# A change to a kernel

A Trainium2 kernel in Tile. Each change is traced through the code before it is run; then its result is given, and at the end why.

## The reference

~~~python
import jax, jax.numpy as jnp
from jax import lax
import numpy as np
D_MODEL = 2048
BATCH = 1
SEQ = 512
DEPTH = 1
CHUNK = 64
N_MIXERS = 2
EPS = 1e-6
SSM_EXPAND = 2
D_INNER = SSM_EXPAND * D_MODEL
SSM_HEADDIM = 64
SSM_HEADS = D_INNER // SSM_HEADDIM
SSM_GROUPS = 8
SSM_HEADS_PER_GROUP = SSM_HEADS // SSM_GROUPS
SSM_STATE = 128
SSM_CONV = 4
SSD_CHUNK = CHUNK
CONV_DIM = D_INNER + 2 * SSM_GROUPS * SSM_STATE
SSM_IN = D_INNER + CONV_DIM + SSM_HEADS
DT_MIN = 1e-3
DT_MAX = 1e-1
POOL_EXPAND = 2
D_POOL = POOL_EXPAND * D_MODEL
POOL_WINDOWS = (2, 4, 8, 16)
POOL_GROUPS = len(POOL_WINDOWS)
POOL_GROUP_DIM = D_POOL // POOL_GROUPS
kernel_name = "hybrid_ssd_multiscale_pool_trunk"
def rmsnorm(x, g):
    xf = x.astype(jnp.float32)
    y = xf * lax.rsqrt(jnp.mean(xf * xf, axis=-1, keepdims=True) + EPS)
    return (y * g.astype(jnp.float32)).astype(x.dtype)
def causal_depthwise_conv(x, w, b):
    k_taps = w.shape[0]
    length = x.shape[1]
    xp = jnp.pad(x, ((0, 0), (k_taps - 1, 0), (0, 0)))
    y = b
    for k in range(k_taps):
        y = y + xp[:, k:k + length] * w[k]
    return y
def ssd_chunked_scan(xdt, a_dt, bm, cm):
    bsz, length, g, r, p = xdt.shape
    n = bm.shape[-1]
    n_chunks = length // SSD_CHUNK
    def to_chunks(t):
        t = t.reshape((bsz, n_chunks, SSD_CHUNK) + t.shape[2:])
        return jnp.moveaxis(t, 1, 0)
    mask = jnp.tril(jnp.ones((SSD_CHUNK, SSD_CHUNK), dtype=bool))[None, :, :, None, None]
    def step(state, inp):
        xc, ac, bc, cc = inp
        cs = jnp.cumsum(ac, axis=1)
        seg = cs[:, :, None] - cs[:, None, :]
        decay = jnp.exp(jnp.where(mask, seg, -jnp.inf))
        cb = jnp.einsum("blgn,bsgn->blsg", cc, bc)
        y_diag = jnp.einsum("blsg,blsgr,bsgrp->blgrp", cb, decay, xc)
        y_off = jnp.einsum("blgn,bgrpn,blgr->blgrp", cc, state, jnp.exp(cs))
        last = cs[:, -1]
        w_in = jnp.exp(last[:, None] - cs)
        new_state = state * jnp.exp(last)[..., None, None] + jnp.einsum(
            "bsgn,bsgr,bsgrp->bgrpn", bc, w_in, xc)
        return new_state, y_diag + y_off
    state0 = jnp.zeros((bsz, g, r, p, n), jnp.float32)
    _, ys = lax.scan(step, state0, (to_chunks(xdt), to_chunks(a_dt), to_chunks(bm), to_chunks(cm)))
    return jnp.moveaxis(ys, 0, 1).reshape(bsz, length, g, r, p)
def ssm_mixer(h, w_in, conv_w, conv_b, dt_bias, a_log, d_skip, norm_g, w_out):
    bsz, length, _ = h.shape
    g, r, p, n = SSM_GROUPS, SSM_HEADS_PER_GROUP, SSM_HEADDIM, SSM_STATE
    proj = h @ w_in
    z = proj[..., :D_INNER]
    xbc = proj[..., D_INNER:D_INNER + CONV_DIM]
    dt = proj[..., D_INNER + CONV_DIM:]
    xbc = jax.nn.silu(causal_depthwise_conv(xbc, conv_w, conv_b)).astype(jnp.float32)
    xs = xbc[..., :D_INNER].reshape(bsz, length, g, r, p)
    bm = xbc[..., D_INNER:D_INNER + g * n].reshape(bsz, length, g, n)
    cm = xbc[..., D_INNER + g * n:].reshape(bsz, length, g, n)
    dt = jax.nn.softplus(dt.astype(jnp.float32) + dt_bias.astype(jnp.float32))
    dt = dt.reshape(bsz, length, g, r)
    a = -jnp.exp(a_log.astype(jnp.float32)).reshape(g, r)
    y = ssd_chunked_scan(xs * dt[..., None], dt * a, bm, cm)
    y = y + d_skip.astype(jnp.float32).reshape(g, r, 1) * xs
    y = y.reshape(bsz, length, D_INNER) * jax.nn.silu(z.astype(jnp.float32))
    y = rmsnorm(y, norm_g)
    return y.astype(h.dtype) @ w_out
def pool_mixer(h, w_in, w_group, scale, w_out):
    bsz, length, _ = h.shape
    proj = h @ w_in
    u = proj[..., :D_POOL].astype(jnp.float32).reshape(bsz, length, POOL_GROUPS, POOL_GROUP_DIM)
    gate = proj[..., D_POOL:].astype(jnp.float32)
    cs = jnp.cumsum(u, axis=1)
    pos = jnp.arange(1, length + 1, dtype=jnp.int32)
    means = []
    for gi, win in enumerate(POOL_WINDOWS):
        c = cs[:, :, gi]
        shifted = jnp.pad(c, ((0, 0), (win, 0), (0, 0)))[:, :length]
        cnt = jnp.minimum(pos, win).astype(jnp.float32)[None, :, None]
        means.append((c - shifted) / cnt)
    mixed = jnp.stack(means, axis=2) - u
    mixed = jnp.einsum("blgc,gcd->blgd", mixed, w_group.astype(jnp.float32))
    mixed = mixed.reshape(bsz, length, D_POOL) * scale.astype(jnp.float32)
    y = mixed * jax.nn.silu(gate)
    return y.astype(h.dtype) @ w_out
def setup_inputs(seed: int = 0) -> dict:
    key = jax.random.key(seed)
    ks = jax.random.split(key, 20)
    n_a = (DEPTH + N_MIXERS - 1) // N_MIXERS
    n_b = DEPTH // N_MIXERS
    f32 = jnp.float32
    x = jax.random.normal(ks[0], (BATCH, SEQ, D_MODEL), f32)
    ln_g = 1.0 + 0.05 * jax.random.normal(ks[1], (DEPTH, D_MODEL), f32)
    final_g = 1.0 + 0.05 * jax.random.normal(ks[2], (D_MODEL,), f32)
    ssm_w_in = jax.random.normal(ks[3], (n_a, D_MODEL, SSM_IN), f32) * D_MODEL ** -0.5
    ssm_conv_w = jax.random.normal(ks[4], (n_a, SSM_CONV, CONV_DIM), f32) * SSM_CONV ** -0.5
    ssm_conv_b = 0.01 * jax.random.normal(ks[5], (n_a, CONV_DIM), f32)
    u_dt = jax.random.uniform(ks[6], (n_a, SSM_HEADS), f32)
    dt0 = jnp.exp(u_dt * (np.log(DT_MAX) - np.log(DT_MIN)) + np.log(DT_MIN))
    ssm_dt_bias = dt0 + jnp.log(-jnp.expm1(-dt0))
    ssm_a_log = jnp.log(jax.random.uniform(ks[7], (n_a, SSM_HEADS), f32, 1.0, 16.0))
    ssm_d = 1.0 + 0.1 * jax.random.normal(ks[8], (n_a, SSM_HEADS), f32)
    ssm_norm_g = 1.0 + 0.05 * jax.random.normal(ks[9], (n_a, D_INNER), f32)
    ssm_w_out = jax.random.normal(ks[10], (n_a, D_INNER, D_MODEL), f32) * D_INNER ** -0.5
    pool_w_in = jax.random.normal(ks[11], (n_b, D_MODEL, 2 * D_POOL), f32) * D_MODEL ** -0.5
    pool_w_group = jax.random.normal(ks[12], (n_b, POOL_GROUPS, POOL_GROUP_DIM, POOL_GROUP_DIM), f32) * POOL_GROUP_DIM ** -0.5
    pool_scale = 1.0 + 0.1 * jax.random.normal(ks[13], (n_b, D_POOL), f32)
    pool_w_out = jax.random.normal(ks[14], (n_b, D_POOL, D_MODEL), f32) * D_POOL ** -0.5
    return {"x": x, "ln_g": ln_g, "final_g": final_g,
            "ssm_w_in": ssm_w_in, "ssm_conv_w": ssm_conv_w, "ssm_conv_b": ssm_conv_b,
            "ssm_dt_bias": ssm_dt_bias, "ssm_a_log": ssm_a_log, "ssm_d": ssm_d,
            "ssm_norm_g": ssm_norm_g, "ssm_w_out": ssm_w_out,
            "pool_w_in": pool_w_in, "pool_w_group": pool_w_group,
            "pool_scale": pool_scale, "pool_w_out": pool_w_out}
def reference(x, ln_g, final_g, ssm_w_in, ssm_conv_w, ssm_conv_b, ssm_dt_bias, ssm_a_log,
              ssm_d, ssm_norm_g, ssm_w_out, pool_w_in, pool_w_group, pool_scale, pool_w_out):
    for i in range(DEPTH):
        j = i // N_MIXERS
        hn = rmsnorm(x, ln_g[i])
        if i % N_MIXERS == 0:
            x = x + ssm_mixer(hn, ssm_w_in[j], ssm_conv_w[j], ssm_conv_b[j], ssm_dt_bias[j],
                              ssm_a_log[j], ssm_d[j], ssm_norm_g[j], ssm_w_out[j])
        else:
            x = x + pool_mixer(hn, pool_w_in[j], pool_w_group[j], pool_scale[j], pool_w_out[j])
    return rmsnorm(x, final_g)
_drawn_inputs = setup_inputs
def setup_inputs(seed=0):
    import zlib
    import numpy as np
    out = dict(_drawn_inputs(seed))
    spreads = {}
    factors = {'ssm_conv_b': 5.767}
    for name, (base, spread) in spreads.items():
        noise = np.random.default_rng([zlib.crc32(name.encode()), seed]).standard_normal(out[name].shape)
        drawn = base * np.exp(spread * noise) if base else spread * noise
        out[name] = __import__('jax').numpy.asarray(drawn.astype(out[name].dtype))
    for name, factor in factors.items():
        out[name] = (out[name] * factor).astype(out[name].dtype)
    return out
~~~

## The kernel

This version passes the check below.

~~~python
from contextlib import ExitStack
import numpy as np
import concourse.bass as bass
import concourse.tile as tile
from concourse import mybir
from concourse._compat import with_exitstack
from concourse.masks import make_identity
F32 = mybir.dt.float32
F32R = mybir.dt.float32r
AF = mybir.ActivationFunctionType
ALU = mybir.AluOpType
MANUAL = {mybir.EngineType.PE, mybir.EngineType.SP}
P = 128
L = 512
DM = 2048
KT = DM // P
DI = 4096
G = 8
H = 64
HD = 64
NC = L // P
UPG = 4
NU = G * UPG
EPS = 1e-6
@with_exitstack
def mamba_layer(ctx: ExitStack, tc: tile.TileContext, d: dict, out: bass.AP):
    nc = tc.nc
    V, S, T, Q = nc.vector, nc.scalar, nc.tensor, nc.gpsimd
    sl = slice(None)
    ctx.enter_context(tc.manual_schedule(engines=MANUAL))
    const = ctx.enter_context(tc.tile_pool(name="const", bufs=1))
    wp = ctx.enter_context(tc.tile_pool(name="wp", bufs=3))
    yp0 = ctx.enter_context(tc.tile_pool(name="yp0", bufs=2))
    dram = ctx.enter_context(tc.tile_pool(name="dram", bufs=1, space=bass.MemoryType.DRAM))
    def psum(name, bufs):
        return tc.tile_pool(name=name, bufs=bufs, space=bass.MemoryType.PSUM)
    ps_mm = ctx.enter_context(psum("ps_mm", 2))
    ph1 = ExitStack()
    sp = ph1.enter_context(tc.tile_pool(name="ssd", bufs=1))
    phx = ExitStack()
    xp = phx.enter_context(tc.tile_pool(name="xhat", bufs=1, side="right"))
    ps_tr = ph1.enter_context(psum("ps_tr", 2))
    ps_yd = ph1.enter_context(psum("ps_yd", 1))
    ps_yo = ph1.enter_context(psum("ps_yo", 1))
    ps_st = ph1.enter_context(psum("ps_st", 1))
    lng = const.tile([P, KT], F32, name="lng")
    S.dma_start(lng, d["lng"])
    one = const.tile([P, 1], F32, name="one")
    V.memset(one, 1.0)
    S.activation(one, one, AF.Identity)
    par = const.tile([P, 48 * 5 + 2 * NU], F32, name="par")
    convw = par[:, 0:192].rearrange("p (t k) -> p t k", k=4)
    convb = par[:, 192:240]
    dskip = par[:, 240:240 + NU]
    ng = par[:, 240 + NU:240 + 2 * NU]
    dab = const.tile([P, 2 * H], F32, name="dab")
    dtb, expa = dab[:, 0:H], dab[:, H:2 * H]
    def load_piece(src, shape, parts=1):
        raw = wp.tile(shape, F32, name="raw", bufs=2)
        n = shape[1] // parts
        for i in range(parts):
            nc.sync.dma_start(raw[:, i * n:(i + 1) * n, :], src[:, i * n:(i + 1) * n, :])
        return raw
    def split_piece(raw, shape, parts=1):
        hi = wp.tile(shape, F32R, name="hi")
        lo = wp.tile(shape, F32R, name="lo")
        n = shape[1] // parts
        for i in range(parts):
            c = slice(i * n, (i + 1) * n)
            S.copy(out=hi[:, c, :], in_=raw[:, c, :])
            V.tensor_tensor(out=lo[:, c, :], in0=raw[:, c, :], in1=hi[:, c, :], op=ALU.subtract)
        return hi, lo
    def rsqrt_small(dst, ssq, pool, n, width, tag, bufs=1):
        v = pool.tile([P, width], F32, name=f"{tag}_v", bufs=bufs)
        V.tensor_scalar(out=v, in0=ssq, scalar1=1.0 / n, scalar2=EPS, op0=ALU.mult, op1=ALU.add)
        r = pool.tile([P, width], F32, name=f"{tag}_r", bufs=bufs)
        S.activation(r, v, AF.Sqrt)
        V.reciprocal(r, r)
        t = pool.tile([P, width], F32, name=f"{tag}_t", bufs=bufs)
        V.tensor_tensor(out=t, in0=r, in1=r, op=ALU.mult)
        V.tensor_tensor(out=t, in0=t, in1=v, op=ALU.mult)
        V.tensor_scalar(out=t, in0=t, scalar1=-0.5, scalar2=1.5, op0=ALU.mult, op1=ALU.add)
        V.tensor_tensor(out=dst, in0=r, in1=t, op=ALU.mult)
    yscr = [dram.tile([P, UPG, L], F32, name=f"yscr{g}") for g in range(G)]
    cscr = dram.tile([H, L], F32, name="cscr")
    escr = dram.tile([H, 2 * P], F32, name="escr")
    seq = [("B", 0), ("C", 0)]
    for u in range(NU):
        if u % UPG == UPG - 1 and u + 1 < NU:
            seq += [("B", (u + 1) // UPG), ("C", (u + 1) // UPG)]
        seq += [("x", u), ("z", u)]
    tile_of = {"z": 0, "x": 32, "B": 64, "C": 72}
    at = {s: i for i, s in enumerate(seq)}
    WSH = [P, 8, P]
    OSH = [P, 2, L]
    NP = 2 * len(seq)
    pieces = {}
    def w_src(n):
        kind, i = seq[n // 2]
        return d["wi"][tile_of[kind] + i, :, (n % 2) * 8:(n % 2) * 8 + 8, :]
    def get_piece(n):
        if n in pieces:
            return
        if n < NP:
            pieces[n] = split_piece(load_piece(w_src(n), WSH), WSH)
        else:
            kb, s, k2 = (n - NP) // 8, (n - NP) // 2 % 4, n % 2
            if kb < G - 1:
                pieces[n] = split_piece(load_piece(d["wo"][kb, s, :, 2 * k2:2 * k2 + 2, :], OSH), OSH)
    xh = [xp.tile([P, L], F32R, name=f"xh{k}") for k in range(KT)]
    xl = [xp.tile([P, L], F32R, name=f"xl{k}") for k in range(KT)]
    xr2 = [sp.tile([P, L + 3], F32, name=f"xr{i}") for i in range(2)]
    xbuf = [("csb", 2, 0), ("csb", 2, 0), ("m", 1, 0), ("msh", 1, 0), ("msl", 1, 0)]
    def load_x(k2):
        name, bufs, _ = xbuf[k2 % 5]
        raw = sp.tile([P, 2, L], F32, name=name, bufs=bufs)
        n = 2 if k2 else 1
        for j in range(0, 2, n):
            nc.sync.dma_start(raw[:, j:j + n, :], d["xT"][:, 2 * k2 + j:2 * k2 + j + n, :])
        return raw
    def split_x(k2, raw):
        for j in range(2):
            k = 2 * k2 + j
            S.activation(xh[k], raw[:, j, :], AF.Identity, scale=lng[:, k:k + 1])
            V.scalar_tensor_tensor(out=xl[k], in0=raw[:, j, :], scalar=lng[:, k:k + 1],
                                   in1=xh[k].bitcast(F32), op0=ALU.mult, op1=ALU.subtract)
    sx = const.tile([P, L], F32, name="sx")
    def square_x(k2, raw):
        S.activation(raw, raw, AF.Square)
        for j in range(2):
            if k2 + j == 0:
                V.tensor_copy(out=sx, in_=raw[:, 0, :])
            else:
                V.tensor_tensor(out=sx, in0=sx, in1=raw[:, j, :], op=ALU.add)
    def mm_k(ps, w, k8, k):
        hi, lo = w
        T.matmul(ps, hi[:, k8, :], xh[k], start=k == 0, stop=False)
        T.matmul(ps, hi[:, k8, :], xl[k], start=False, stop=False)
        T.matmul(ps, lo[:, k8, :], xh[k], start=False, stop=k == KT - 1)
    ps_bc = ps_yd.tile([P, 2, L], F32, name="yd")
    w0, raws, xraw = {}, {}, {}
    def bc_raw(t, half):
        raws[t, half] = wp.tile(WSH, F32, name="raw", bufs=2)
        w0[t, half] = (wp.tile(WSH, F32R, name="hi"), wp.tile(WSH, F32R, name="lo"))
    def bc_load(t, half, c):
        nc.sync.dma_start(raws[t, half][:, c, :], w_src(2 * t + half)[:, c, :])
    def bc_split(t, half, c):
        raw, (hi, lo) = raws[t, half], w0[t, half]
        S.copy(out=hi[:, c, :], in_=raw[:, c, :])
        V.tensor_tensor(out=lo[:, c, :], in0=raw[:, c, :], in1=hi[:, c, :], op=ALU.subtract)
    q0, q1 = slice(0, 4), slice(4, 8)
    for t in range(2):
        bc_raw(t, 0)
    bc_load(0, 0, q0)
    xraw[0] = load_x(0)
    bc_load(1, 0, q0)
    xraw[1] = load_x(1)
    bc_load(0, 0, q1)
    bc_load(1, 0, q1)
    xraw[2] = load_x(2)
    for k in range(KT):
        if k == 0:
            bc_split(0, 0, q0)
            split_x(0, xraw[0])
            bc_split(1, 0, q0)
        elif k % 2 == 0:
            split_x(k // 2, xraw[k // 2])
        if k % 2 == 0:
            square_x(k // 2, xraw.pop(k // 2))
        if k == 2:
            for t in range(2):
                bc_split(t, 0, q1)
            xraw[3] = load_x(3)
        if k == 4:
            for t in range(2):
                bc_raw(t, 1)
                bc_load(t, 1, sl)
                if t == 0:
                    xraw[4] = load_x(4)
            xraw[5] = load_x(5)
        if k == 6:
            for t in range(2):
                bc_split(t, 1, q0)
            xraw[6] = load_x(6)
            xraw[7] = load_x(7)
        if k == 8:
            for t in range(2):
                bc_split(t, 1, q1)
        if k == 10:
            nc.sync.dma_start(par, d["par"])
            get_piece(4)
            nc.sync.dma_start(dab, d["dab"].partition_broadcast(P))
        if k == 12:
            get_piece(5)
        for t in range(2):
            mm_k(ps_bc[:, t, :], w0[t, k // 8], k % 8, k)
    ident = const.tile([P, P], F32, name="ident")
    make_identity(nc, ident)
    mask = const.tile([P, 3, P], F32, name="mask")
    Q.memset(mask, 1.0)
    for i in (0, 2):
        Q.affine_select(out=mask[:, i, :], in_=mask[:, i, :], compare_op=ALU.is_ge, fill=0.0, base=0,
                        pattern=[[1, P]], channel_multiplier=-1)
    tri = mask[:, 0, :]
    ones = const.tile([P, P], F32, name="ones")
    Q.memset(ones, 1.0)
    for x in xr2:
        Q.memset(x[:, 0:3], 0.0)
    rtok = const.tile([P, NC], F32, name="rtok")
    rbc = const.tile([P, L], F32, name="rbc")
    def x_norm():
        pssq = ps_tr.tile([P, L], F32, name="tr")
        for c in range(NC):
            T.matmul(pssq[:, c:c + 1], sx[:, c * P:(c + 1) * P], ones[:, 0:1], start=True, stop=True)
        rsqrt_small(rtok, pssq[:, 0:NC], const, DM, NC, "rx")
        diag = sp.tile([P, NC, P], F32, name="xs", bufs=2)
        for c in range(NC):
            V.tensor_scalar(out=diag[:, c, :], in0=ident, scalar1=rtok[:, c:c + 1], scalar2=None, op0=ALU.mult)
        def rest():
            prb = ps_tr.tile([P, L], F32, name="tr")
            for c in range(NC):
                T.matmul(prb[:, c * P:(c + 1) * P], ones, diag[:, c, :], start=True, stop=True)
            V.tensor_copy(out=rbc, in_=prb)
        return rest
    dt = const.tile([P, NC, H], F32, name="dt")
    cs = const.tile([P, NC, H], F32, name="cs")
    wl = const.tile([P, NC, H], F32, name="wl")
    win = const.tile([P, 2, H], F32, name="win")
    dts = {}
    def dt_load():
        wd = load_piece(d["wdt"], [P, KT, HD])
        wa = [sp.tile([P, KT // 2, P], F32R, name=n) for n in ("msh", "msl")]
        for i in range(2):
            c = slice(i * 8, i * 8 + 8)
            S.copy(out=wa[i][:, :, 0:H], in_=wd[:, c, :])
            V.tensor_tensor(out=wa[i][:, :, H:P], in0=wd[:, c, :], in1=wa[i][:, :, 0:H], op=ALU.subtract)
        dts["w"] = wa
    def dt_mm():
        ps = ps_tr.tile([P, L], F32, name="tr")
        for k in range(KT):
            w = dts["w"][k // 8][:, k % 8, :]
            T.matmul(ps, w, xh[k], start=k == 0, stop=False)
            T.matmul(ps, w, xl[k], start=False, stop=k == KT - 1)
        dr = sp.tile([P, L], F32, name="xs", bufs=2)
        V.tensor_tensor(out=dr, in0=ps, in1=rbc, op=ALU.mult)
        dts["r"] = dr
    def dt_softplus():
        pt = ps_tr.tile([P, NC, P], F32, name="tr")
        for c in range(NC):
            T.transpose(pt[:, c, :], dts["r"][:, c * P:(c + 1) * P], ident)
        t0 = sp.tile([P, NC, H], F32, name="z", bufs=2)
        t1 = sp.tile([P, NC, H], F32, name="y", bufs=2)
        t2 = sp.tile([P, NC, H], F32, name="z", bufs=2)
        V.tensor_tensor(out=t0, in0=pt[:, :, 0:H], in1=dtb.unsqueeze(1).to_broadcast([P, NC, H]), op=ALU.add)
        V.tensor_tensor(out=t0, in0=pt[:, :, H:P], in1=t0, op=ALU.add)
        V.scalar_tensor_tensor(out=t1, in0=t0, scalar=-1.0, in1=t0, op0=ALU.mult, op1=ALU.max)
        S.activation(t1, t1, AF.Exp, scale=-1.0)
        V.tensor_scalar(out=t2, in0=t1, scalar1=2.0, scalar2=None, op0=ALU.add)
        V.reciprocal(t2, t2)
        V.tensor_tensor(out=t1, in0=t1, in1=t2, op=ALU.mult)
        V.tensor_tensor(out=t2, in0=t1, in1=t1, op=ALU.mult)
        q = sp.tile([P, NC, H], F32, name="y", bufs=2)
        V.tensor_scalar(out=q, in0=t2, scalar1=1.0 / 17, scalar2=None, op0=ALU.mult)
        for n in (15, 13, 11, 9, 7, 5, 3):
            V.scalar_tensor_tensor(out=q, in0=q, scalar=1.0 / n, in1=t2, op0=ALU.add, op1=ALU.mult)
        V.scalar_tensor_tensor(out=q, in0=q, scalar=1.0, in1=t1, op0=ALU.add, op1=ALU.mult)
        V.tensor_scalar(out=t0, in0=t0, scalar1=0.0, scalar2=None, op0=ALU.max)
        V.scalar_tensor_tensor(out=dt, in0=q, scalar=2.0, in1=t0, op0=ALU.mult, op1=ALU.add)
        S.activation(expa, expa, AF.Exp)
        V.scalar_tensor_tensor(out=t1, in0=dt, scalar=-1.0, in1=expa.unsqueeze(1).to_broadcast([P, NC, H]),
                               op0=ALU.mult, op1=ALU.mult)
        dts["a"] = t1
    def dt_sums():
        pc = ps_tr.tile([P, NC, H], F32, name="tr")
        T.matmul(pc, tri, dts["a"], start=True, stop=True)
        V.tensor_copy(out=cs, in_=pc)
        pl = ps_tr.tile([P, NC, H], F32, name="tr")
        T.matmul(pl, ones, dts["a"], start=True, stop=True)
        V.tensor_tensor(out=wl, in0=pl, in1=cs, op=ALU.subtract)
        V.tensor_tensor(out=win[:, 0, :], in0=pl[:, 1, :], in1=wl[:, 0, :], op=ALU.add)
        V.tensor_copy(out=win[:, 1, :], in_=wl[:, 1, :])
        S.activation(win, win, AF.Exp)
    def dt_spread():
        pct = ps_tr.tile([H, NC, P], F32, name="tr")
        for c in range(NC):
            T.transpose(pct[:, c, :], cs[:, c, :], ident)
        cst = sp.tile([H, NC, P], F32, name="z", bufs=2)
        V.tensor_copy(out=cst, in_=pct)
        nc.sync.dma_start(cscr, cst.rearrange("h c l -> h (c l)"))
        ec = sp.tile([H, 2, P], F32, name="y", bufs=2)
        S.activation(ec[:, 0, :], cst[:, 2, :], AF.Exp)
        S.activation(ec[:, 1, :], cst[:, 3, :], AF.Exp, bias=cst[:, 2, P - 1:P])
        nc.sync.dma_start(escr, ec.rearrange("h c l -> h (c l)"))
    nconv = [0]
    def conv_silu(ps, t, name, bufs):
        xr = xr2[nconv[0] % 2]
        nconv[0] += 1
        V.tensor_tensor(out=xr[:, 3:L + 3], in0=ps, in1=rbc, op=ALU.mult)
        ca = sp.tile([P, L], F32, name=name, bufs=bufs)
        V.tensor_scalar(out=ca, in0=xr[:, 3:L + 3], scalar1=convw[:, t, 3:4], scalar2=convb[:, t:t + 1],
                        op0=ALU.mult, op1=ALU.add)
        for k in range(3):
            V.scalar_tensor_tensor(out=ca, in0=xr[:, k:k + L], scalar=convw[:, t, k:k + 1], in1=ca,
                                   op0=ALU.mult, op1=ALU.add)
        S.activation(ca, ca, AF.Silu)
        return ca
    def split(src, shape, name, bufs=1):
        hi = sp.tile(shape, F32R, name=name + "h", bufs=bufs)
        lo = sp.tile(shape, F32R, name=name + "l", bufs=bufs)
        S.copy(out=hi, in_=src)
        V.tensor_tensor(out=lo, in0=src, in1=hi, op=ALU.subtract)
        return hi, lo
    def mm3(o, a, b, sa, sb):
        T.matmul(o, a[0][sa], b[0][sb], start=True, stop=False)
        T.matmul(o, a[0][sa], b[1][sb], start=False, stop=False)
        T.matmul(o, a[1][sa], b[0][sb], start=False, stop=True)
    gr = [dict() for _ in range(G)]
    un = [dict() for _ in range(NU)]
    def g_b(g, ps):
        gr[g]["Bs"] = conv_silu(ps, 32 + g, "bc", 2)
        gr[g]["B"] = split(gr[g]["Bs"], [P, L], "bs")
    def g_bt(g):
        pbt = ps_tr.tile([P, 2, P], F32, name="tr")
        for c in range(2):
            T.transpose(pbt[:, c, :], gr[g]["Bs"][:, c * P:(c + 1) * P], ident)
        gr[g]["Bt"] = split(pbt, [P, 2, P], "bt", 2)
    def g_c(g, ps):
        gr[g]["C"] = split(conv_silu(ps, 40 + g, "bc", 2), [P, L], "cst", 2)
    def g_cb(g):
        cbm = sp.tile([P, 2, 3, P], F32, name="cbm")
        for i in range(2):
            pcb = ps_tr.tile([P, 3, P], F32, name="tr")
            s0 = slice(i * 2 * P, i * 2 * P + P)
            s1 = slice(i * 2 * P + P, (i + 1) * 2 * P)
            l2 = slice(i * 2 * P, (i + 1) * 2 * P)
            mm3(pcb[:, 0:2, :], gr[g]["B"], gr[g]["C"], (sl, s0), (sl, l2))
            mm3(pcb[:, 2, :], gr[g]["B"], gr[g]["C"], (sl, s1), (sl, s1))
            V.tensor_tensor(out=cbm[:, i], in0=pcb, in1=mask, op=ALU.mult)
        gr[g]["cbm"] = cbm
    def u_load(u):
        csb = sp.tile([P, 2, L], F32, name="csb", bufs=2)
        nc.sync.dma_start(csb, cscr[2 * u:2 * u + 2, :].partition_broadcast(P))
        ecs = sp.tile([P, 2 * P], F32, name="ecs", bufs=3)
        for hh in range(2):
            nc.sync.dma_start(ecs[hh * HD:hh * HD + HD, :], escr[2 * u + hh, :].partition_broadcast(HD))
        un[u]["csb"], un[u]["ecs"] = csb, ecs
    def u_decay(u):
        csb, h0, cbm = un[u]["csb"], 2 * u, gr[u // UPG]["cbm"]
        m = sp.tile([P, 2, 6 * P], F32, name="m")
        ma = m[:, :, 0:4 * P].rearrange("p c (h l) -> p c h l", h=2)
        mb = m[:, :, 4 * P:6 * P].rearrange("p c (h l) -> p c h l", h=2)
        for i in range(2):
            for hh in range(2):
                h = h0 + hh
                la = csb[:, hh, i * 2 * P:i * 2 * P + P]
                lb = csb[:, hh, i * 2 * P + P:(i + 1) * 2 * P]
                V.tensor_scalar(out=ma[:, i, hh, 0:P], in0=la, scalar1=cs[:, 2 * i, h:h + 1], scalar2=0.0,
                                op0=ALU.subtract, op1=ALU.min)
                V.tensor_scalar(out=ma[:, i, hh, P:2 * P], in0=lb, scalar1=wl[:, 2 * i, h:h + 1], scalar2=0.0,
                                op0=ALU.add, op1=ALU.min)
                V.tensor_scalar(out=mb[:, i, hh, :], in0=lb, scalar1=cs[:, 2 * i + 1, h:h + 1], scalar2=0.0,
                                op0=ALU.subtract, op1=ALU.min)
        S.activation(m, m, AF.Exp)
        for i in range(2):
            V.tensor_tensor(out=ma[:, i], in0=ma[:, i], op=ALU.mult,
                            in1=cbm[:, i, 0:2, :].rearrange("p b l -> p (b l)").unsqueeze(1).to_broadcast([P, 2, 2 * P]))
            V.tensor_tensor(out=mb[:, i], in0=mb[:, i], op=ALU.mult,
                            in1=cbm[:, i, 2, :].unsqueeze(1).to_broadcast([P, 2, P]))
        un[u]["ms"] = split(m, [P, 2, 6 * P], "ms")
    def u_x(u, ps):
        un[u]["xs"] = conv_silu(ps, u, "xs", 2)
    def u_xt(u):
        xs, h0 = un[u]["xs"], 2 * u
        pt = ps_tr.tile([P, NC, 2, HD], F32, name="tr")
        for c in range(NC):
            T.transpose(pt[:, c], xs[:, c * P:(c + 1) * P], ident)
        xd = sp.tile([P, NC, 2, HD], F32, name="xd")
        V.tensor_tensor(out=xd, in0=pt, in1=dt[:, :, h0:h0 + 2].unsqueeze(3).to_broadcast([P, NC, 2, HD]),
                        op=ALU.mult)
        xw = sp.tile([P, 2, 2, HD], F32, name="xw")
        V.tensor_tensor(out=xw, in0=xd[:, 0:2],
                        in1=win[:, :, h0:h0 + 2].unsqueeze(3).to_broadcast([P, 2, 2, HD]), op=ALU.mult)
        un[u]["xws"] = split(xw, [P, 2, 2, HD], "xws")
        un[u]["xdt"] = split(xd, [P, NC, 2, HD], "xdt")
    def u_state(u):
        pst = ps_st.tile([P, 2 * HD], F32, name="st")
        Bt, xw = gr[u // UPG]["Bt"], un[u]["xws"]
        terms = [(Bt[0], xw[0]), (Bt[0], xw[1]), (Bt[1], xw[0])]
        for c in range(2):
            for i, (a, b) in enumerate(terms):
                T.matmul(pst, a[:, c, :], b[:, c].rearrange("p h d -> p (h d)"), start=c + i == 0, stop=c + i == 3)
        un[u]["sts"] = split(pst, [P, 2 * HD], "sts")
    def u_yd(u, i):
        if i == 0:
            un[u]["pyd"] = ps_yd.tile([P, 2, 2, 2 * P], F32, name="yd")
        pyd, xs = un[u]["pyd"], un[u]["xs"]
        x, m = un[u]["xdt"], un[u]["ms"]
        terms = [(x[0], m[0]), (x[0], m[1]), (x[1], m[0])]
        for j, (a, b) in enumerate(terms):
            T.matmul(pyd[:, i].rearrange("p h l -> p (h l)"), a[:, 2 * i].rearrange("p h d -> p (h d)"),
                     b[:, i, 0:4 * P], start=j == 0, stop=False)
        for j, (a, b) in enumerate(terms):
            T.matmul(pyd[:, i, :, P:2 * P], a[:, 2 * i + 1].rearrange("p h d -> p (h d)"),
                     b[:, i, 4 * P:6 * P].rearrange("p (h l) -> p h l", h=2), start=False, stop=j == 2)
        if i == 1:
            y = sp.tile([P, L], F32, name="y", bufs=2)
            for hh in range(2):
                r = slice(hh * HD, hh * HD + HD)
                V.scalar_tensor_tensor(out=y[r].rearrange("p (c l) -> p c l", c=2),
                                       in0=xs[r].rearrange("p (c l) -> p c l", c=2),
                                       scalar=dskip[r, u:u + 1], in1=pyd[r, :, hh, :],
                                       op0=ALU.mult, op1=ALU.add)
            un[u]["y"] = y
    def u_z(u, ps):
        z = sp.tile([P, L], F32, name="z", bufs=2)
        V.tensor_tensor(out=z, in0=ps, in1=rbc, op=ALU.mult)
        S.activation(z, z, AF.Silu)
        un[u]["z"] = z
    def u_yo(u):
        y, ecs = un[u]["y"], un[u]["ecs"]
        pyo = ps_yo.tile([P, 2 * P], F32, name="yo")
        mm3(pyo, un[u]["sts"], gr[u // UPG]["C"], (sl,), (sl, slice(2 * P, L)))
        V.tensor_tensor(out=ecs, in0=pyo, in1=ecs, op=ALU.mult)
        V.tensor_tensor(out=y[:, 2 * P:L], in0=y[:, 2 * P:L], in1=ecs, op=ALU.add)
        V.tensor_tensor(out=y, in0=y, in1=un[u]["z"], op=ALU.mult)
        nc.sync.dma_start(yscr[u // UPG][:, u % UPG, :], y)
        sq = sp.tile([P, L], F32, name="z", bufs=2)
        if u == 0:
            S.activation(sx, y, AF.Square)
        else:
            S.activation(sq, y, AF.Square)
            V.tensor_tensor(out=sx, in0=sx, in1=sq, op=ALU.add)
    ev = {}
    def add(step, f, *a):
        ev.setdefault(step, []).append((f, a))
    for g in range(G):
        b = at["B", g] * KT
        if g:
            add(b + 25, g_bt, g)
            add(b + 52, g_cb, g)
    for u in range(NU):
        b = at["x", u] * KT
        if u > 1:
            add(b - 14, u_load, u)
            add(b + (5 if u > 2 else 14), u_decay, u)
            add(b + 25, u_xt, u)
            add(b + 33, u_state, u)
            add(b + 34, u_yd, u, 0)
            add(b + 36, u_yd, u, 1)
            add(b + 42, u_yo, u)
        elif u == 1:
            add(b + 13, u_load, u)
            add(b + 25, u_xt, u)
            add(b + 31, u_decay, u)
            add(b + 33, u_state, u)
            add(b + 44, u_yd, u, 0)
            add(b + 45, u_yd, u, 1)
            add(b + 48, u_yo, u)
        else:
            add(b + 45, u_xt, u)
            add(b + 52, u_decay, u)
            add(b + 53, u_state, u)
            add(b + 61, u_yd, u, 0)
            add(b + 62, u_yd, u, 1)
            add(b + 66, u_yo, u)
    def run(step):
        for f, a in ev.pop(step, ()):
            f(*a)
    def finish(n, ps):
        kind, i = seq[n]
        {"B": g_b, "C": g_c, "x": u_x, "z": u_z}[kind](i, ps)
    def load_y(kb, pool):
        yh, yl = [], []
        for k2 in range(2):
            yr = pool.tile([P, 2, L], F32, name="yr", bufs=1)
            nc.sync.dma_start(yr, yscr[kb][:, 2 * k2:2 * k2 + 2, :])
            h = pool.tile([P, 2, L], F32R, name="yh", bufs=2)
            lo = pool.tile([P, 2, L], F32R, name="yl", bufs=2)
            for j in range(2):
                kk = kb * 4 + k2 * 2 + j
                S.activation(h[:, j, :], yr[:, j, :], AF.Identity, scale=ng[:, kk:kk + 1])
                V.scalar_tensor_tensor(out=lo[:, j, :], in0=yr[:, j, :], scalar=ng[:, kk:kk + 1],
                                       in1=h[:, j, :].bitcast(F32), op0=ALU.mult, op1=ALU.subtract)
                yh.append(h[:, j, :])
                yl.append(lo[:, j, :])
        return yh, yl
    ys = {}
    def first_y():
        ys[0] = load_y(0, yp0)
    add(len(seq) * KT - 60, first_y)
    b0 = 2 * KT
    st = {}
    def norm_a():
        st["rest"] = x_norm()
    def norm_b():
        st["rest"]()
        finish(0, ps_bc[:, 0, :])
        finish(1, ps_bc[:, 1, :])
    add(b0 + 3, dt_load)
    add(b0 + 5, norm_a)
    add(b0 + 14, norm_b)
    add(b0 + 16, dt_mm)
    add(b0 + 17, g_bt, 0)
    add(b0 + 20, dt_softplus)
    add(b0 + 24, g_cb, 0)
    add(b0 + 42, dt_sums)
    add(b0 + 44, dt_spread)
    add(b0 + 44, u_load, 0)
    for n in range(2, len(seq)):
        ps = None
        for k in range(KT):
            if k % 8 == 0:
                get_piece(2 * n + k // 8 + 2)
            run(n * KT + k)
            if ps is None:
                ps = ps_mm.tile([P, L], F32, name="mm")
            mm_k(ps, pieces[2 * n + k // 8], k % 8, k)
            if k % 8 == 7:
                del pieces[2 * n + k // 8]
        finish(n, ps)
    phx.close()
    op = ctx.enter_context(tc.tile_pool(name="op", bufs=1, side="right"))
    acc = [op.tile([P, DM], F32, name=f"acc{t}") for t in range(NC)]
    step = len(seq) * KT
    def mm_o(ps, y, w, t):
        tt = slice(t * P, (t + 1) * P)
        for k in range(4):
            hi, lo = w[k // 2]
            hi, lo = hi[:, k % 2, :], lo[:, k % 2, :]
            T.matmul(ps, y[0][k][:, tt], hi, start=k == 0, stop=False)
            T.matmul(ps, y[0][k][:, tt], lo, start=False, stop=False)
            T.matmul(ps, y[1][k][:, tt], hi, start=False, stop=k == 3)
    def y_norm():
        pssq = ps_tr.tile([P, L], F32, name="tr")
        for c in range(NC):
            T.matmul(pssq[:, c:c + 1], sx[:, c * P:(c + 1) * P], ones[:, 0:1], start=True, stop=True)
        rsqrt_small(ry, pssq[:, 0:NC], const, DI, NC, "ry")
    ry = const.tile([P, NC], F32, name="ry")
    ps_o = ps_mm
    add(max(ev) + 8, y_norm)
    wlast = []
    def last_piece(i):
        s, k2 = i // 2, i % 2
        raw = load_piece(d["wo"][G - 1, s, :, 2 * k2:2 * k2 + 2, :], OSH)
        hi = fp.tile(OSH, F32R, name=f"hi{i}")
        lo = fp.tile(OSH, F32R, name=f"lo{i}")
        S.copy(out=hi, in_=raw)
        V.tensor_tensor(out=lo, in0=raw, in1=hi, op=ALU.subtract)
        wlast.append((hi, lo))
    for kb in range(G - 1):
        for s in range(4):
            n0 = NP + (kb * 4 + s) * 2
            for t in range(NC):
                if t % 2 == 0:
                    get_piece(n0 + 2 + t // 2)
                if kb > 2 and s % 2 and t == 1:
                    last_piece(2 * (kb - 3) + s // 2)
                if s == 1 and t == 0:
                    ys[kb + 1] = load_y(kb + 1, yp0 if kb % 2 else op)
                for k in range(4):
                    run(step)
                    step += 1
                c = slice(s * L, (s + 1) * L)
                a = acc[t][:, c]
                if kb == 1:
                    xt = fp.tile([P, L], F32, name="xt", bufs=3)
                    nc.sync.dma_start(xt, d["x"][t * P:(t + 1) * P, c])
                    V.scalar_tensor_tensor(out=a, in0=a, scalar=ry[:, t:t + 1], in1=xt, op0=ALU.mult, op1=ALU.add)
                ps = ps_o.tile([P, L], F32, name="mm")
                mm_o(ps, ys[kb], (pieces[n0], pieces[n0 + 1]), t)
                if kb == 0:
                    S.copy(out=a, in_=ps)
                else:
                    V.scalar_tensor_tensor(out=a, in0=ps, scalar=ry[:, t:t + 1], in1=a, op0=ALU.mult, op1=ALU.add)
            del pieces[n0], pieces[n0 + 1]
        if kb == 0:
            assert not ev
            ph1.close()
            ps_o = ctx.enter_context(psum("ps_o", 6))
            fp = ctx.enter_context(tc.tile_pool(name="fp", bufs=1))
            fg = fp.tile([P, DM], F32, name="fg")
            nc.sync.dma_start(fg, d["fg"].partition_broadcast(P))
    kb = G - 1
    for t in range(NC):
        ss = fp.tile([P, 4], F32, name="ss", bufs=2)
        xg = op.tile([P, DM], F32, name="xg")
        for s in range(4):
            ps = ps_o.tile([P, L], F32, name="mm")
            mm_o(ps, ys[kb], wlast[2 * s:2 * s + 2], t)
            a = acc[t][:, s * L:(s + 1) * L]
            V.scalar_tensor_tensor(out=a, in0=ps, scalar=ry[:, t:t + 1], in1=a, op0=ALU.mult, op1=ALU.add)
            sq = fp.tile([P, L], F32, name="sq", bufs=2)
            S.activation(sq, a, AF.Square, accum_out=ss[:, s:s + 1])
            V.tensor_tensor(out=xg[:, s * L:(s + 1) * L], in0=a, in1=fg[:, s * L:(s + 1) * L], op=ALU.mult)
        s1 = fp.tile([P, 1], F32, name="s1", bufs=2)
        V.tensor_reduce(out=s1, in_=ss, axis=mybir.AxisListType.X, op=ALU.add)
        ro = fp.tile([P, 1], F32, name="ro", bufs=2)
        rsqrt_small(ro, s1, fp, DM, 1, "ro", 2)
        for i in range(2):
            c = slice(i * (DM // 2), (i + 1) * (DM // 2))
            if i == 0:
                V.tensor_scalar(out=xg[:, c], in0=xg[:, c], scalar1=ro, scalar2=None, op0=ALU.mult)
            else:
                S.activation(xg[:, c], xg[:, c], AF.Identity, scale=ro)
            (nc.sync, nc.scalar)[i].dma_start(out[t * P:(t + 1) * P, c], xg[:, c])
def layout(x, ln_g, final_g, w_in, conv_w, conv_b, dt_bias, a_log, dsk, norm_g, w_out):
    c = np.ascontiguousarray
    w = w_in[0]
    return {
        "x": c(x[0]),
        "xT": c(x[0].T.reshape(KT, P, L).transpose(1, 0, 2)),
        "lng": c(ln_g[0].reshape(KT, P).T),
        "fg": c(final_g),
        "wi": c(w[:, :10240].reshape(KT, P, 80, P).transpose(2, 1, 0, 3)),
        "wdt": c(w[:, 10240:].reshape(KT, P, H).transpose(1, 0, 2)),
        "par": c(np.concatenate([conv_w[0].reshape(4, 48, P).transpose(2, 1, 0).reshape(P, 192),
                                 conv_b[0].reshape(48, P).T, np.repeat(dsk[0], HD).reshape(NU, P).T,
                                 norm_g[0].reshape(NU, P).T], axis=1)),
        "dab": c(np.concatenate([dt_bias[0], a_log[0]])),
        "wo": c(w_out[0].reshape(G, 4, P, 4, L).transpose(0, 3, 2, 1, 4)),
    }
def kernel(x, ln_g, final_g, ssm_w_in, ssm_conv_w, ssm_conv_b, ssm_dt_bias, ssm_a_log, ssm_d,
           ssm_norm_g, ssm_w_out, **unused):
    import concourse.bacc as bacc
    from concourse.bass_utils import run_bass_kernel_spmd
    arrays = layout(*[np.asarray(a) for a in (x, ln_g, final_g, ssm_w_in, ssm_conv_w, ssm_conv_b,
                                              ssm_dt_bias, ssm_a_log, ssm_d, ssm_norm_g, ssm_w_out)])
    nc = bacc.Bacc("TRN2", target_bir_lowering=False, num_devices=1)
    d = {n: nc.dram_tensor(f"in_{n}", a.shape, mybir.dt.from_np(a.dtype), kind="ExternalInput").ap()
         for n, a in arrays.items()}
    out = nc.dram_tensor("out", (L, DM), F32, kind="ExternalOutput").ap()
    with tile.TileContext(nc) as tc:
        mamba_layer(tc, d, out)
    r = run_bass_kernel_spmd(nc, [{f"in_{n}": a for n, a in arrays.items()}], core_ids=[0])
    return r.results[0]["out"].reshape(1, L, DM)
~~~

## The check

Each version is built for the chip and then run in the instruction-level simulator with its race detector on. The run must end, and the outputs must be finite and agree with the reference within bounds. A version can fail by a data race, a semaphore race, a deadlock, NaN or inf, wrong values, a read of memory that it has not written, or a refusal by the build. The simulator fills memory that was never written with NaN and refuses most reads of bytes that still belong to an earlier tile. Tile gives a tile its slot at its first write; tiles of one tag take their slots in the order in which the code first writes them, while other ready work may be reordered; a deadlock over slots is found when the kernel is built.

## Change 1, to the kernel above

~~~diff
--- before.py
+++ after.py
@@ -61,9 +61,10 @@
         for i in range(parts):
             nc.sync.dma_start(raw[:, i * n:(i + 1) * n, :], src[:, i * n:(i + 1) * n, :])
         return raw
-    def split_piece(raw, shape, parts=1):
-        hi = wp.tile(shape, F32R, name="hi")
-        lo = wp.tile(shape, F32R, name="lo")
+    def split_piece(raw, shape, parts=1, pool=None):
+        pool = pool or wp
+        hi = pool.tile(shape, F32R, name="hi")
+        lo = pool.tile(shape, F32R, name="lo")
         n = shape[1] // parts
         for i in range(parts):
             c = slice(i * n, (i + 1) * n)
@@ -106,7 +107,8 @@
         else:
             kb, s, k2 = (n - NP) // 8, (n - NP) // 2 % 4, n % 2
             if kb < G - 1:
-                pieces[n] = split_piece(load_piece(d["wo"][kb, s, :, 2 * k2:2 * k2 + 2, :], OSH), OSH)
+                pieces[n] = split_piece(load_piece(d["wo"][kb, s, :, 2 * k2:2 * k2 + 2, :], OSH), OSH, 1,
+                                        op if n % 4 == 3 else wp)
     xh = [xp.tile([P, L], F32R, name=f"xh{k}") for k in range(KT)]
     xl = [xp.tile([P, L], F32R, name=f"xl{k}") for k in range(KT)]
     xr2 = [sp.tile([P, L + 3], F32, name=f"xr{i}") for i in range(2)]
@@ -125,13 +127,20 @@
             V.scalar_tensor_tensor(out=xl[k], in0=raw[:, j, :], scalar=lng[:, k:k + 1],
                                    in1=xh[k].bitcast(F32), op0=ALU.mult, op1=ALU.subtract)
     sx = const.tile([P, L], F32, name="sx")
+    sqs = []
+    sqbuf = [(n, 2) for n in ("xs", "bc", "y", "z", "csth", "cstl") for _ in range(2)] + \
+        [(n, 1) for n in ("xd", "xdth", "xdtl", "bsh")]
     def square_x(k2, raw):
-        S.activation(raw, raw, AF.Square)
         for j in range(2):
-            if k2 + j == 0:
-                V.tensor_copy(out=sx, in_=raw[:, 0, :])
-            else:
-                V.tensor_tensor(out=sx, in0=sx, in1=raw[:, j, :], op=ALU.add)
+            name, bufs = sqbuf[2 * k2 + j]
+            sq = sp.tile([P, L], F32, name=name, bufs=bufs)
+            S.activation(sq, raw[:, j, :], AF.Square)
+            sqs.append(sq)
+    def add_x(k):
+        if k == 0:
+            V.tensor_tensor(out=sx, in0=sqs[0], in1=sqs[1], op=ALU.add)
+        elif k > 1:
+            V.tensor_tensor(out=sx, in0=sx, in1=sqs[k], op=ALU.add)
     def mm_k(ps, w, k8, k):
         hi, lo = w
         T.matmul(ps, hi[:, k8, :], xh[k], start=k == 0, stop=False)
@@ -141,7 +150,8 @@
     w0, raws, xraw = {}, {}, {}
     def bc_raw(t, half):
         raws[t, half] = wp.tile(WSH, F32, name="raw", bufs=2)
-        w0[t, half] = (wp.tile(WSH, F32R, name="hi"), wp.tile(WSH, F32R, name="lo"))
+        pool, a, b = (yp0, "yh", "yl") if t and half else (wp, "hi", "lo")
+        w0[t, half] = (pool.tile(WSH, F32R, name=a), pool.tile(WSH, F32R, name=b))
     def bc_load(t, half, c):
         nc.sync.dma_start(raws[t, half][:, c, :], w_src(2 * t + half)[:, c, :])
     def bc_split(t, half, c):
@@ -213,7 +223,7 @@
         for c in range(NC):
             T.matmul(pssq[:, c:c + 1], sx[:, c * P:(c + 1) * P], ones[:, 0:1], start=True, stop=True)
         rsqrt_small(rtok, pssq[:, 0:NC], const, DM, NC, "rx")
-        diag = sp.tile([P, NC, P], F32, name="xs", bufs=2)
+        diag = sp.tile([P, NC, P], F32, name="z", bufs=2)
         for c in range(NC):
             V.tensor_scalar(out=diag[:, c, :], in0=ident, scalar1=rtok[:, c:c + 1], scalar2=None, op0=ALU.mult)
         def rest():
@@ -241,7 +251,7 @@
             w = dts["w"][k // 8][:, k % 8, :]
             T.matmul(ps, w, xh[k], start=k == 0, stop=False)
             T.matmul(ps, w, xl[k], start=False, stop=k == KT - 1)
-        dr = sp.tile([P, L], F32, name="xs", bufs=2)
+        dr = sp.tile([P, L], F32, name="y", bufs=2)
         V.tensor_tensor(out=dr, in0=ps, in1=rbc, op=ALU.mult)
         dts["r"] = dr
     def dt_softplus():
@@ -284,7 +294,7 @@
         pct = ps_tr.tile([H, NC, P], F32, name="tr")
         for c in range(NC):
             T.transpose(pct[:, c, :], cs[:, c, :], ident)
-        cst = sp.tile([H, NC, P], F32, name="z", bufs=2)
+        cst = sp.tile([H, NC, P], F32, name="xd")
         V.tensor_copy(out=cst, in_=pct)
         nc.sync.dma_start(cscr, cst.rearrange("h c l -> h (c l)"))
         ec = sp.tile([H, 2, P], F32, name="y", bufs=2)
@@ -424,7 +434,7 @@
         V.tensor_tensor(out=y[:, 2 * P:L], in0=y[:, 2 * P:L], in1=ecs, op=ALU.add)
         V.tensor_tensor(out=y, in0=y, in1=un[u]["z"], op=ALU.mult)
         nc.sync.dma_start(yscr[u // UPG][:, u % UPG, :], y)
-        sq = sp.tile([P, L], F32, name="z", bufs=2)
+        sq = un[u]["z"]
         if u == 0:
             S.activation(sx, y, AF.Square)
         else:
@@ -436,33 +446,15 @@
     for g in range(G):
         b = at["B", g] * KT
         if g:
-            add(b + 25, g_bt, g)
+            add(b + (25 if g > 1 else 30), g_bt, g)
             add(b + 52, g_cb, g)
     for u in range(NU):
         b = at["x", u] * KT
-        if u > 1:
-            add(b - 14, u_load, u)
-            add(b + (5 if u > 2 else 14), u_decay, u)
-            add(b + 25, u_xt, u)
-            add(b + 33, u_state, u)
-            add(b + 34, u_yd, u, 0)
-            add(b + 36, u_yd, u, 1)
-            add(b + 42, u_yo, u)
-        elif u == 1:
-            add(b + 13, u_load, u)
-            add(b + 25, u_xt, u)
-            add(b + 31, u_decay, u)
-            add(b + 33, u_state, u)
-            add(b + 44, u_yd, u, 0)
-            add(b + 45, u_yd, u, 1)
-            add(b + 48, u_yo, u)
-        else:
-            add(b + 45, u_xt, u)
-            add(b + 52, u_decay, u)
-            add(b + 53, u_state, u)
-            add(b + 61, u_yd, u, 0)
-            add(b + 62, u_yd, u, 1)
-            add(b + 66, u_yo, u)
+        w = [-14, 7, 27, 34, 36, 37, 43]
+        if u < 4:
+            w = [[57, 62, 54, 68, 78, 79, 82], [26, 50, 49, 58, 74, 75, 78], [2, 44, 45, 52, 62, 63, 66], [-14, 7, 29, 36, 37, 38, 45]][u]
+        for o, f in zip(w, (u_load, u_decay, u_xt, u_state, lambda u: u_yd(u, 0), lambda u: u_yd(u, 1), u_yo)):
+            add(b + o, f, u)
     def run(step):
         for f, a in ev.pop(step, ()):
             f(*a)
@@ -487,7 +479,7 @@
     ys = {}
     def first_y():
         ys[0] = load_y(0, yp0)
-    add(len(seq) * KT - 60, first_y)
+    add(len(seq) * KT - 56, first_y)
     b0 = 2 * KT
     st = {}
     def norm_a():
@@ -496,16 +488,18 @@
         st["rest"]()
         finish(0, ps_bc[:, 0, :])
         finish(1, ps_bc[:, 1, :])
+        finish(2, st["x0"])
+    for k in range(KT):
+        add(b0 + k // 2, add_x, k)
     add(b0 + 3, dt_load)
-    add(b0 + 5, norm_a)
-    add(b0 + 14, norm_b)
+    add(b0 + 10, norm_a)
+    add(b0 + 16, norm_b)
     add(b0 + 16, dt_mm)
-    add(b0 + 17, g_bt, 0)
-    add(b0 + 20, dt_softplus)
-    add(b0 + 24, g_cb, 0)
-    add(b0 + 42, dt_sums)
-    add(b0 + 44, dt_spread)
-    add(b0 + 44, u_load, 0)
+    add(b0 + 30, g_bt, 0)
+    add(b0 + 26, dt_softplus)
+    add(b0 + 37, g_cb, 0)
+    add(b0 + 53, dt_sums)
+    add(b0 + 56, dt_spread)
     for n in range(2, len(seq)):
         ps = None
         for k in range(KT):
@@ -517,8 +511,12 @@
             mm_k(ps, pieces[2 * n + k // 8], k % 8, k)
             if k % 8 == 7:
                 del pieces[2 * n + k // 8]
-        finish(n, ps)
+        if n == 2:
+            st["x0"] = ps
+        else:
+            finish(n, ps)
     phx.close()
+    assert NP + 3 not in pieces
     op = ctx.enter_context(tc.tile_pool(name="op", bufs=1, side="right"))
     acc = [op.tile([P, DM], F32, name=f"acc{t}") for t in range(NC)]
     step = len(seq) * KT
@@ -542,8 +540,8 @@
     def last_piece(i):
         s, k2 = i // 2, i % 2
         raw = load_piece(d["wo"][G - 1, s, :, 2 * k2:2 * k2 + 2, :], OSH)
-        hi = fp.tile(OSH, F32R, name=f"hi{i}")
-        lo = fp.tile(OSH, F32R, name=f"lo{i}")
+        hi = fp.tile(OSH, F32R, name=f"hi{i}") if i < 7 else op.tile(OSH, F32R, name="hi")
+        lo = fp.tile(OSH, F32R, name=f"lo{i}") if i < 7 else op.tile(OSH, F32R, name="lo")
         S.copy(out=hi, in_=raw)
         V.tensor_tensor(out=lo, in0=raw, in1=hi, op=ALU.subtract)
         wlast.append((hi, lo))
@@ -553,8 +551,8 @@
             for t in range(NC):
                 if t % 2 == 0:
                     get_piece(n0 + 2 + t // 2)
-                if kb > 2 and s % 2 and t == 1:
-                    last_piece(2 * (kb - 3) + s // 2)
+                if kb > 2 and s % 2 and t == 1 and len(wlast) < 7:
+                    last_piece(len(wlast))
                 if s == 1 and t == 0:
                     ys[kb + 1] = load_y(kb + 1, yp0 if kb % 2 else op)
                 for k in range(4):
@@ -562,7 +560,7 @@
                     step += 1
                 c = slice(s * L, (s + 1) * L)
                 a = acc[t][:, c]
-                if kb == 1:
+                if kb == 1 + t:
                     xt = fp.tile([P, L], F32, name="xt", bufs=3)
                     nc.sync.dma_start(xt, d["x"][t * P:(t + 1) * P, c])
                     V.scalar_tensor_tensor(out=a, in0=a, scalar=ry[:, t:t + 1], in1=xt, op0=ALU.mult, op1=ALU.add)
@@ -570,6 +568,8 @@
                 mm_o(ps, ys[kb], (pieces[n0], pieces[n0 + 1]), t)
                 if kb == 0:
                     S.copy(out=a, in_=ps)
+                elif kb <= t:
+                    V.tensor_tensor(out=a, in0=ps, in1=a, op=ALU.add)
                 else:
                     V.scalar_tensor_tensor(out=a, in0=ps, scalar=ry[:, t:t + 1], in1=a, op0=ALU.mult, op1=ALU.add)
             del pieces[n0], pieces[n0 + 1]
@@ -581,9 +581,10 @@
             fg = fp.tile([P, DM], F32, name="fg")
             nc.sync.dma_start(fg, d["fg"].partition_broadcast(P))
     kb = G - 1
+    last_piece(7)
     for t in range(NC):
         ss = fp.tile([P, 4], F32, name="ss", bufs=2)
-        xg = op.tile([P, DM], F32, name="xg")
+        xg = acc[t - 1] if t else fp.tile([P, DM], F32, name="xg")
         for s in range(4):
             ps = ps_o.tile([P, L], F32, name="mm")
             mm_o(ps, ys[kb], wlast[2 * s:2 * s + 2], t)
@@ -596,13 +597,14 @@
         V.tensor_reduce(out=s1, in_=ss, axis=mybir.AxisListType.X, op=ALU.add)
         ro = fp.tile([P, 1], F32, name="ro", bufs=2)
         rsqrt_small(ro, s1, fp, DM, 1, "ro", 2)
-        for i in range(2):
-            c = slice(i * (DM // 2), (i + 1) * (DM // 2))
-            if i == 0:
+        n = 2 if t < NC - 1 else 4
+        for i in range(n):
+            c = slice(i * (DM // n), (i + 1) * (DM // n))
+            if i < n - 1:
                 V.tensor_scalar(out=xg[:, c], in0=xg[:, c], scalar1=ro, scalar2=None, op0=ALU.mult)
             else:
                 S.activation(xg[:, c], xg[:, c], AF.Identity, scale=ro)
-            (nc.sync, nc.scalar)[i].dma_start(out[t * P:(t + 1) * P, c], xg[:, c])
+            (nc.sync, nc.scalar)[i // (n - 1)].dma_start(out[t * P:(t + 1) * P, c], xg[:, c])
 def layout(x, ln_g, final_g, w_in, conv_w, conv_b, dt_bias, a_log, dsk, norm_g, w_out):
     c = np.ascontiguousarray
     w = w_in[0]
~~~

### Trace

1. The hunks, in order.
- `split_piece` takes a pool; `wo` pieces with `n % 4 == 3` go to tags "hi"/"lo" of `op` (bufs 1).
- `square_x` writes 16 tiles `sq` [128,512] under borrowed `sp` tags; `add_x` sums them into `sx`.
- `w0[1,1]` moves to `yp0` tags "yh"/"yl".
- `diag` moves to tag "z", `dr` to "y", `cst` to "xd".
- `u_yo` squares into `un[u]["z"]`.
- The steps of `g_bt`, the `u_*` events, `first_y`, norm and dt events change.
- `finish(2)` moves into `norm_b`; an assert is added.
- `last_piece(7)` goes to `op` after the loop.
- The residual add moves to `kb == 1 + t`, with unscaled adds for `kb <= t`.
- `xg` becomes `acc[t-1]`, or an `fp` tile for t=0; the last store has 4 parts.

2. Timeline. `seq` indices: B0 0, C0 1, x0 2, z0 3, x1 4, z1 5, x2 6, z2 7, B1 8, C1 9, x3 10, z3 11, x4 12; 80 entries, NP=160, b0=32. `finish(n)` follows step 16n+15: z0 after 63, x1 79, z1 95, x2 111, z2 127, B1 143, C1 159, x3 175, z3 191.
Events: `add_x` 32–39, `dt_load` 35, `norm_a` 42, `norm_b` then `dt_mm` 48, `dt_softplus` 58, `g_bt` 0 at 62, `g_cb` 0 at 69, `dt_sums` 85, `dt_spread` 88, `g_bt` 1 at 158, `g_cb` 1 at 180.
Units as (load, decay, xt, state, yd0, yd1, yo):
- u0: 89, 94, 86, 100, 110, 111, 114
- u1: 90, 114, 113, 122, 138, 139, 142
- u2: 98, 140, 141, 148, 158, 159, 162
- u3: 146, 167, 189, 196, 197, 198, 205
- u4: 178, 199, 219, 226, 228, 229, 235

3. Squares. `sqbuf` has 12+4=16 entries, two per 2-slot tag and one per 1-slot tag, all live until 32–39. Does anything claim those tags earlier? `dt_load` at 35 takes "raw", "msh", "msl" only; the first claim is `diag` at 42. Each tag is already 2048 B per partition, so none grows. `add_x(0)` adds `sqs[0]+sqs[1]`, k=1 is skipped, and k=2..15 accumulate. All 16 terms are in `sx` before `x_norm` reads it at 42.

4. Producers before readers. `rest` writes `rbc` at 48, ahead of `finish(0..2)` and `dt_mm`, which was added after `norm_b`. `u_xt(0)` at 86 reads `dt` (58) and `win` (85). `u_load(0)` at 89 reads `cscr` and `escr`, written at 88. `u_decay(0)` at 94 reads `cbm` (69), `cs` and `wl` (85). `u_state(0)` at 100 reads `Bt` (62). `u_yo` for u0..u3 at 114, 142, 162, 205 follows z0..z3. `u_xt(3)` at 189 follows x3. Every read has a writer earlier in the code.

5. Two-slot tags: is a slot requested while both holders have later readers?
- "xs": xs0 from 48, xs1 after 79, xs2 after step 111. The last read of xs0 is `in0=xs[r]` in `u_yd(0,1)` at step 111, traced before `finish(6)`. The margin is under one step and it holds. xs3 needs xs1, freed at 139.
- "z": `diag` 42–48, `t0` and `t2` within 58, z0, z1; z2 after 127 needs z0, freed at 114; z3 needs z1, freed at 142.
- "y": `dr` 48, `t1` 58–85; `q` needs the slot of `dr`, whose transposes open `dt_softplus`. Then `ec` 88, y0 111–114, y1 139–142, y2 159–162.
- "csb": load 2 at 98 follows decay 0 at 94; load 3 at 146 follows 114.
- "ecs" (3 slots): load 3 at 146 follows `u_yo(0)` at 114.
- "bc", "cst", "bt": Bs1 is read at 158; C0 lives to 205 beside C1 only.
None of these blocks.

6. One-slot tags. "msh"/"msl": decay 94, 114, 140, 167, 199 each follow the previous yd1 (111, 139, 159, 198). "xdth"/"xdtl": xt 113, 141, 189, 219 likewise. "xwsh": xt follows state 100, 122, 148, 196. "stsh": state 122, 148, 196, 226 follows yo 114, 142, 162, 205. "xd": u0's tile is consumed within 86, `cst` [64,4,128] takes the slot at 88, u1 at 113. `cbm`: decay 3 at 167 precedes `g_cb(1)` at 180, which precedes decay 4 at 199. The ordering works for all six.

7. Steady state, spacing 32. Next decay at +39 follows yd1 at +37; next state at +66 follows yo at +43. At a group edge `g_cb` lands at x7's +20, between decay 7 (+7) and decay 8 (+39). Last unit: b=1248, yo at 1291, `y_norm` at 1299, inside kb=0's steps 1280–1343, so `assert not ev` holds.

8. PSUM. "mm" has 2 slots: x0 is held to 48, z0 takes the second at 48, x1 reuses the first at 64. `ps_bc` is freed at 48, before `pyd` at 110. Bank count is unchanged at 2+2+2+1+1=8.

9. `sq = un[u]["z"]`: the last use of the gate is `in1=un[u]["z"]`, traced before `S.activation(sq, y, AF.Square)`. Both touch the same tile, so Tile orders the write after that read.

10. Weights. `w0[1,1]` is 4096 B, equal to "yh" [128,2,512], with `yp0` bufs 2; it is read by k=15, long before `first_y` at 1224. The main loop fetches up to piece 2·79+1+2=161, so 163 is absent and `op` exists when first named. At n0=162: `wp` holds 162, 164, 165 and `op` holds 163. At n0=164, t=2, piece 167 replaces 163, last read at s=1. Piece 215 is the last `op` holder, read at kb=6, s=3, before `last_piece(7)`. The loop offers 8 calls, capped at i=0..6 in the old order, so `wlast` ends with 8 ordered entries.

11. Space. `op` drops `xg` (8 KiB) and gains hi/lo (8 KiB). `fp` drops hi7/lo7 and gains `xg`, 8 KiB each way. No pool grows.

12. Output sum. t=0: kb0 copy; kb1 `a*ry + xt`, then scaled adds. t=3: kb0 copy, kb1–3 plain adds, kb4 `a*ry + xt`, then kb4–7 scaled adds. Each gives ry·Σps + x, with the residual added once and the latest at kb=4 ≤ 6. The new `tensor_tensor` has one PSUM input; the Trainium skill's page "PSUM — Partial Sum Buffer" allows VectorE at most one.

13. Final stage. At t=1 `xg` is `acc[0]`, last read as `a` at t=0; at t=2 `xg` is `acc[1]`, while the store of t=1 reads `acc[0]`. No tile is both a pending source and a new target. All four `s` slices are written before scaling. For n=2, `i // 1` gives 0, 1; for n=4, `i // 3` gives 0, 0, 0, 1, with 512-column slices covering 2048.

14. Weighing. No slot cycle, early read, growth or arithmetic change was found. The riskiest new access is the third "xs" tile at `finish(6)`; it is closed by the offset 79 in u0's list, which places `u_yd(0, 1)` at step 111, just ahead. A slot deadlock found at build is the largest remaining risk. The forecast is a pass.

Verdict before the run: it passes the check (chance of passing: 88 in 100).

### Result

The version passed the check.

## Why change 1 passed

A near version gave wrong values:

~~~text
output 0 (1, 512, 2048): relative error 1.805e-01 (under 2e-2 is asked for); farthest at (0, 167, 983): 1.0027341842651367 for -0.5234033465385437
~~~

From that version to this one:

~~~diff
--- before.py
+++ after.py
@@ -569,4 +569,6 @@
                 if kb == 0:
                     S.copy(out=a, in_=ps)
+                elif kb <= t:
+                    V.tensor_tensor(out=a, in0=ps, in1=a, op=ALU.add)
                 else:
                     V.scalar_tensor_tensor(out=a, in0=ps, scalar=ry[:, t:t + 1], in1=a, op0=ALU.mult, op1=ALU.add)
~~~

The change moves the rescale of the accumulator from `kb == 1` to `if kb == 1 + t`. The `scalar_tensor_tensor` under that test multiplies everything already in `a` by `ry[:, t:t + 1]` and adds `xt`. The rule comes from the code: each of the 8 partial products must meet `ry` exactly once. In the first kernel only the `kb == 0` copy preceded the rescale, so every later add could carry `ry` itself. After the move, the partials of kb=1..t also precede it.

The branch `elif kb <= t: V.tensor_tensor(out=a, in0=ps, in1=a, op=ALU.add)` adds those partials unscaled. For t=3, kb=0..3 enter raw, the rescale at kb=4 scales them once, and kb=4..7 enter through the scaled add.

The near version lacks the branch, so kb=1..t fall to the `else`, are scaled there, and are scaled again at kb=1+t. One partial in eight carries `ry` squared for t=1, two for t=2, three for t=3, and none for t=0. `y_norm` writes `ry` during kb=0, so the values stay finite and are only wrong. The message agrees: relative error 1.805e-01, farthest at row 167, which lies in t=1 (rows 128 to 255). The error by block of rows was not run.

On a chip. No chip run of this version is shown, and a pass in the simulator leaves that open.

The trace in hindsight. Step 12 decided the case: it ran t=0 and t=3 by hand, listed "kb1–3 plain adds" ahead of the rescale at kb4, and found each partial scaled once. That is the branch the near version lacks. Step 14 ranked the third "xs" tile as the riskiest access and did not name this sum. The result settles the doubt left there: the build found no deadlock over slots, with `u_yd(0, 1)` at step 111 just ahead of `finish(6)`. Step 11 compared tile sizes without a total, and the build accepted the pools. No step rested on left-out lines or a guess.

To carry over. When a change moves an in-place rescale of an accumulator to a later trip of the loop, list for each row block which partial sums enter before it and which after, and count how many times each meets the scale.
